# A change to a kernel

A Trainium2 kernel in raw Bass. Each change is traced through the code before it is run; then its result is given, and at the end why.

## The inputs

From the reference program:

~~~python
D_MODEL = 1024
BATCH = 1
SEQ = 256
DEPTH = 2
GRID_W = 64
CTX_LEN = 256
FNET_GROUPS = 4
FNET_GROUP_DIM = 128
FNET_WIDTH = FNET_GROUPS * FNET_GROUP_DIM
NA_HEADS = 8
NA_HEAD_DIM = 64
NA_WIDTH = NA_HEADS * NA_HEAD_DIM
NA_KH = 8
NA_KW = 16
NA_SCALE = NA_HEAD_DIM ** -0.5
MLA_HEADS = 8
MLA_Q_LORA = 256
MLA_KV_LORA = 128
MLA_NOPE_DIM = 64
MLA_ROPE_DIM = 32
MLA_V_DIM = 64
MLA_WIDTH = MLA_HEADS * MLA_V_DIM
MLA_SCALE = (MLA_NOPE_DIM + MLA_ROPE_DIM) ** -0.5
ATTN_BLOCK = 128
ROPE_BASE = 10000.0
N_BRANCH = 3
BRANCH_DIM = 512
FFN_HIDDEN = -(-8 * D_MODEL // (3 * 256)) * 256
NORM_EPS = 1e-5
DEEPNORM_ALPHA = (2 * DEPTH) ** 0.25
DEEPNORM_BETA = (8 * DEPTH) ** -0.25
IN_SIZES = (FNET_WIDTH, NA_WIDTH, NA_WIDTH, NA_WIDTH, MLA_Q_LORA, MLA_KV_LORA, MLA_ROPE_DIM, N_BRANCH * D_MODEL)
IN_DIM = int(sum(IN_SIZES))
IN_OFFSETS = [int(v) for v in np.cumsum(IN_SIZES)[:-1]]
N_MIXERS = 2
N_LAYERS_A = (DEPTH + N_MIXERS - 1) // N_MIXERS
LRU_WIDTH = D_MODEL
def setup_inputs(seed=0):
    out = dict(first_inputs(seed))
    for name, value in second_inputs(seed + 1).items():
        if name != "x":
            out[name + "_2"] = value
    return out
def setup_inputs(seed=0):
    import zlib
    import numpy as np
    out = dict(_drawn_inputs(seed))
    spreads = {}
    factors = {'c_ctx': 3.597,
     'b_mod': 3.173,
     'mla_q_norm_g': 8.0,
     'mla_kv_norm_g': 8.0,
     'w_qr': 4.685,
     'na_rpb': 8.0,
     'norm_mix_g_2': 3.459,
     'lru_b_y_2': 8.0,
     'lru_b_in_2': 6.433,
     'lru_conv_b_2': 5.9,
     'lru_b_a_2': 8.0,
     'lru_b_x_2': 8.0,
     'lru_b_out_2': 22.759,
     'norm_ffn_g_2': 3.703,
     'pool_scale_2': 4.201}
    for name, (base, spread) in spreads.items():
        noise = np.random.default_rng([zlib.crc32(name.encode()), seed]).standard_normal(out[name].shape)
        drawn = base * np.exp(spread * noise) if base else spread * noise
        out[name] = jnp.asarray(drawn.astype(out[name].dtype))
    for name, factor in factors.items():
        out[name] = (out[name] * factor).astype(out[name].dtype)
    return out
~~~

## The kernel

This version passes the check below. Parts that the changes do not touch are left out, as marked.

~~~python
from contextlib import ExitStack
import numpy as np
import concourse.bass as bass
from concourse import mybir
F32 = mybir.dt.float32
F32R = mybir.dt.float32r
ALU = mybir.AluOpType
ACT = mybir.ActivationFunctionType
AX = mybir.AxisListType
P = 128
D = 1024
KT = D // P
SEQ = 256
CTX = 256
TOK = SEQ + CTX
GRID_W = 64
HEADS = 8
# ... lines 18 to 25 left out
RPB_RUN = 5 * 31 + GRID_W
# ... lines 27 to 29 left out
C_POOL = C_DFT + 256 + 512 + 512
C_ALL = C_POOL + 4 * SEQ
# ... lines 32 to 48 left out
    inv = 10000.0 ** (-np.arange(8, dtype=np.float64) / 8)
    ang = np.concatenate([(pos // GRID_W)[:, None] * inv, (pos % GRID_W)[:, None] * inv], 1)
    for half in range(2):
# ... lines 52 to 71 left out
    for half in range(2):
        rows = slice(half * P, half * P + P)
        at = C_DFT + 256 + half * SEQ
# ... lines 75 to 86 left out
    def __init__(self, eng, sems, own, dry=False):
# ... lines 88 to 100 left out
    def at(self, name, further=0):
        return self.value(name, self.start[name] + further)
    def own(self, name):
        return self.value(name, self.count[name])
    def up(self, name, by=1):
        assert name in self.names, name
        self.count[name] += by
        return self.sems[name]
OWN = {
# ... lines 110 to 120 stand in the diff
    offset = [16512]
    def sb(name, shape, dt=F32, at=None):
        size = 4
        for s in shape[1:]:
# ... lines 125 to 130 left out
    X = sb("X", [P, KT, TOK])
    AH_AT = offset[0]
    AH = sb("AH", [P, KT, TOK], F32R)
# ... lines 134 to 140 left out
    YH = sb("YH", [P, 4, TOK], F32R)
    YL = sb("YL", [P, 4, TOK], F32R)
    MACC = sb("MACC", [P, KT, TOK])
    VEC = sb("VEC", [P, 4, P])
# ... lines 145 to 149 left out
    DER = sb("DER", [P, 12, KT])
    SM = sb("SM", [P, 16])
    REG = offset[0]
    def reg(name, at, shape, dt=F32):
        return sb(name, shape, dt, at=REG + 4 * at)
# ... lines 155 to 178 left out
    S1 = reg("S1", 10240, [P, TOK])
# ... lines 180 to 189 left out
    VROWS = reg("VROWS", 8192, [P, 4, P])
    GB = reg("GB", 0, [P, KT, SEQ])
    XR = reg("XR", 2048, [P, KT, 260])
    XC = reg("XC", 4128, [P, KT, SEQ])
    LA = reg("LA", 6176, [P, KT, SEQ])
    LT = reg("LT", 8224, [P, KT, SEQ])
    GI = reg("GI", 10272, [P, KT, SEQ])
    PA = reg("PA", 2048, [P, KT, SEQ])
    PS1 = reg("PS1", 4096, [P, KT, SEQ + 16])
    PS2 = reg("PS2", 6272, [P, KT, SEQ + 16])
    PINV = reg("PINV", 8448, [P, 4, SEQ])
    OUTT = reg("OUTT", 2048, [P, KT, SEQ])
    OUTS = reg("OUTS", 4096, [P, 2, D])
    assert offset[0] + 53248 <= 229344, offset[0]
    PS = [stack.enter_context(nc.psum_tensor(f"ps{b}", [P, 512], F32)) for b in range(8)]
    sem = {n: stack.enter_context(nc.semaphore(n)) for names in OWN.values() for n in names}
    Y8H, Y8L = (y[:, :, :].rearrange("p a b -> p (a b)").rearrange("p (k n) -> p k n", k=KT) for y in (YH, YL))
    IDENT = CON[:, C_ID:C_ID + P]
# ... lines 208 to 232 left out
        def at(self, K):
            return self.chunk if not self.per_turn or K.turn is None else K.turn * self.per_turn + self.chunk
# ... lines 235 to 246 left out
                e.wait_ge(sem["side_added"], K.at("side_added", j))
# ... lines 248 to 254 left out
        def act(self, e, K, j):
            e.wait_ge(sem["side_rows"], K.at("side_rows", j + 1))
            e.activation(MODROW[:, :], PS[4][:, :], ACT.Copy).then_inc(K.up("side_row_copied"), 1)
# ... lines 258 to 276 left out
    class Unit:
# ... lines 278 to 282 left out
        tokens = (0, TOK)
        nxt = None
        loaded = False
        ready = None
# ... lines 287 to 305 left out
        def sp(self, e, K):
            if not self.loaded:
                self.load(e, K)
            if self.side:
                self.side.sp(e, K, 0)
# ... lines 311 to 313 left out
                    e.wait_ge(sem["weight_low"], K.at("weight_low", 2 * p - 6))
# ... lines 315 to 335 left out
        def pe(self, e, K):
            waited = -1
            if self.side and self.by_k:
                self.side.pe_rows(e, K, 0)
            for m, k in self.order():
                if self.side and (m, k) == (1, 0) and not self.by_k:
                    self.side.pe_rows(e, K, 0)
                if self.side and (m, k) == (3, 0) and not self.by_k:
                    self.side.pe_turn(e, K, 0)
                c0, c1 = self.wide(m)
                ps = PS[m][:, 0:c1 - c0]
                xh, xl = self.moving(m, k, c0, c1)
                if k == 0:
# ... lines 349 to 358 stand in the diff
                if k == self.kt - 1:
                    ins.then_inc(K.up("products"), 1)
            if self.side and self.by_k:
                self.side.pe_turn(e, K, 0)
            fa, fd = K.s("act_read"), K.s("dve_read")
            for m in range(4):
                if self.read[m] == "a":
                    fa += 1
                    K.bank[m] = ("act_read", fa)
# ... lines 368 to 373 stand in the diff
            return 4 if self.hold else m + 1
        def act(self, e, K):
            for m in range(4):
                if self.side and not self.hold and m == (0 if self.by_k else 1):
                    self.side.act(e, K, 0)
                e.wait_ge(sem["products"], K.at("products", self.freed(m)))
# ... lines 380 to 384 left out
        def dve(self, e, K):
            for m in range(4):
                if self.nxt:
                    self.nxt.split_dve(e, K, m)
                e.wait_ge(sem["products"], K.at("products", m + 1))
                self.read_dve(e, K, m)
                if m == 3 and self.side:
                    self.side.dve(e, K, 0)
        def pool(self, e, K):
            pass
# ... lines 395 to 402 left out
        def sp(self, e, K):
            self.unit.load(e, K)
# ... lines 405 to 407 left out
        def act(self, e, K):
            for m in range(4):
                self.unit.split_act(e, K, m, 1)
        def dve(self, e, K):
            for m in range(4):
                self.unit.split_dve(e, K, m)
# ... lines 414 to 427 left out
    class Gelu(Copied):
        def read_act(self, e, K, m):
            i = self.tile0 + m
            e.activation(GB[:, i, :], PS[m][:, 0:SEQ], ACT.Gelu_apprx_tanh, bias=vec("lru_b_y_2", i)) \
                .then_inc(K.up("act_read"), 1)
# ... lines 433 to 437 left out
                e.wait_ge(sem["weight_low"], K.at("weight_low", m - 3))
# ... lines 439 to 453 left out
    class Branch(Columns):
# ... lines 455 to 457 left out
        def read_dve(self, e, K, m):
# ... lines 459 to 461 left out
            e.wait_ge(sem["act_read"], K.at("act_read", -4 + m + 1))
            if self.b == 0:
                e.tensor_tensor(acc, ps, gate, ALU.mult).then_inc(K.up("dve_read"), 1)
                return
            tmp = HT[:, m % 2, c0:c1]
            e.tensor_tensor(tmp, ps, gate, ALU.mult).then_inc(K.up("dve_read"), 1)
            e.wait_ge(sem["dve_read"], K.own("dve_read"))
            e.tensor_tensor(acc, acc, tmp, ALU.add).then_inc(K.up("dve_done"), 1)
            e.wait_ge(sem["dve_done"], K.own("dve_done"))
            if self.b == 2:
                e.tensor_copy(HH[:, i, c0:c1], acc).then_inc(K.up("dve_done"), 1)
                e.wait_ge(sem["dve_done"], K.own("dve_done"))
                e.tensor_tensor(HL[:, i, c0:c1], acc, HH[:, i, c0:c1].bitcast(F32), ALU.subtract) \
                    .then_inc(K.up("hidden_low"), 1)
    def stats_pool(e, K, first, tiles, c0, c1, mean, ready):
        for n, k in enumerate(tiles):
            e.wait_ge(sem[ready], K.at(ready, n + 1))
            z = X[:, k, c0:c1]
            if first and n == 0:
                if mean:
                    e.tensor_copy(S1[:, c0:c1], z).then_inc(K.up("pool_done"), 1)
                e.tensor_tensor(S2[:, c0:c1], z, z, ALU.mult).then_inc(K.up("pool_done"), 1)
                e.wait_ge(sem["pool_done"], K.own("pool_done"))
            else:
                if mean:
                    e.tensor_tensor(S1[:, c0:c1], S1[:, c0:c1], z, ALU.add).then_inc(K.up("pool_done"), 1)
                e.tensor_tensor(SQ[:, c0:c1], z, z, ALU.mult).then_inc(K.up("pool_done"), 1)
                e.wait_ge(sem["pool_done"], K.own("pool_done"))
                e.tensor_tensor(S2[:, c0:c1], S2[:, c0:c1], SQ[:, c0:c1], ALU.add).then_inc(K.up("pool_done"), 1)
                e.wait_ge(sem["pool_done"], K.own("pool_done"))
    class Residual(Columns):
        read = "dddd"
        stats = True
        def read_dve(self, e, K, m):
            i = self.tile0 + m
            c0, c1 = self.tokens
            if self.bias:
# ... lines 499 to 501 left out
                e.wait_ge(sem["dve_done"], K.own("dve_done"))
                e.tensor_tensor(X[:, i, 0:SEQ], X[:, i, 0:SEQ], tmp, ALU.add).then_inc(K.up("dve_read"), 1)
# ... lines 504 to 508 left out
        def dve(self, e, K):
            if self.first and self.stats and K.turn is not None:
                e.wait_ge(sem["pool_done"], K.at("pool_done"))
            if self.prep:
                self.prep(e, K)
            super().dve(e, K)
        def pool(self, e, K):
            if self.stats:
                c0, c1 = self.tokens
                stats_pool(e, K, self.first, range(self.tile0, self.tile0 + 4), c0, c1, self.mean,
                           "dve_read")
# ... lines 520 to 529 left out
                e.wait_ge(sem["dve_read"], K.at("dve_read", m - 1))
# ... lines 531 to 537 left out
            e.wait_ge(sem["act_read"], K.at("act_read", j + 1))
            e.tensor_tensor(HT[:, j, c0:c1], PS[m][:, 0:c1 - c0], SG[:, j, c0:c1], ALU.mult).then_inc(K.up("dve_read"), 1)
            e.wait_ge(sem["dve_read"], K.own("dve_read"))
            e.tensor_copy(HH[:, h, c0:c1], HT[:, j, c0:c1]).then_inc(K.up("dve_done"), 1)
            e.wait_ge(sem["dve_done"], K.own("dve_done"))
            e.tensor_tensor(HL[:, h, c0:c1], HT[:, j, c0:c1], HH[:, h, c0:c1].bitcast(F32), ALU.subtract) \
                .then_inc(K.up("hidden_low"), 1)
            e.wait_ge(sem["hidden_low"], K.own("hidden_low"))
    class UpSquared(Columns):
        read = "dddd"
        tokens = (0, SEQ)
# ... lines 549 to 552 left out
            e.wait_ge(sem["act_read"], K.at("act_read", m + 1))
# ... lines 554 to 556 left out
            e.wait_ge(sem["dve_read"], K.own("dve_read"))
            e.tensor_copy(HH[:, h, 0:SEQ], ht).then_inc(K.up("dve_done"), 1)
            e.wait_ge(sem["dve_done"], K.own("dve_done"))
            e.tensor_tensor(HL[:, h, 0:SEQ], ht, HH[:, h, 0:SEQ].bitcast(F32), ALU.subtract).then_inc(K.up("hidden_low"), 1)
# ... lines 561 to 565 left out
        ready = ("hidden_low", True)
# ... lines 567 to 571 left out
    class Norm:
        def __init__(self, tokens=(0, TOK), mean=True, write_x=True, to="a", eps=LN_EPS, stats=False, prep=None,
                     g=None, b=None, sc=None, sh=None, split=False):
# ... lines 575 to 578 left out
        def sp(self, e, K):
            pass
# ... lines 581 to 586 left out
                e.wait_ge(sem["pool_done"], K.at("pool_done"))
            else:
                e.wait_ge(sem["dve_done"], K.at("dve_done"))
# ... lines 590 to 603 left out
                e.tensor_scalar(MU[:, c0:c1], PS[4][:, 0:n], 1.0 / D, None, ALU.mult).then_inc(K.up("dve_done"), 1)
                e.wait_ge(sem["dve_done"], K.own("dve_done"))
                e.tensor_tensor(var, MU[:, c0:c1], MU[:, c0:c1], ALU.mult).then_inc(K.up("dve_done"), 1)
                e.wait_ge(sem["dve_done"], K.own("dve_done"))
                e.scalar_tensor_tensor(out=var, in0=PS[5][:, 0:n], scalar=1.0 / D, in1=var, op0=ALU.mult,
                                       op1=ALU.subtract).then_inc(K.up("dve_done"), 1)
                e.wait_ge(sem["dve_done"], K.own("dve_done"))
                e.tensor_scalar(var, var, 0.0, self.eps, ALU.max, ALU.add).then_inc(K.up("var_done"), 1)
            else:
                e.tensor_scalar(var, PS[5][:, 0:n], 1.0 / D, self.eps, ALU.mult, ALU.add).then_inc(K.up("var_done"), 1)
            e.wait_ge(sem["root_done"], K.at("root_done", 1))
# ... lines 615 to 621 left out
            e.wait_ge(sem["dve_done"], K.own("dve_done"))
# ... lines 623 to 628 left out
                    e.tensor_tensor(t, X[:, k, c0:c1], MU[:, c0:c1], ALU.subtract).then_inc(K.up("dve_done"), 1)
                    e.wait_ge(sem["dve_done"], K.own("dve_done"))
                    e.tensor_tensor(t, t, RSTD[:, c0:c1], ALU.mult).then_inc(K.up("centred"), 1)
                else:
                    e.tensor_tensor(t, X[:, k, c0:c1], RSTD[:, c0:c1], ALU.mult).then_inc(K.up("centred"), 1)
# ... lines 634 to 638 left out
                    e.wait_ge(sem["modulated"], K.at("modulated", k + 1))
                    a = A32[:, k % 2, c0:c1]
                    e.tensor_copy(AH[:, k, c0:c1], a).then_inc(K.up("dve_done"), 1)
                    e.wait_ge(sem["dve_done"], K.own("dve_done"))
# ... lines 643 to 646 left out
            e.wait_ge(sem["var_done"], K.at("var_done", 1))
            e.activation(VAR[:, c0:c1], VAR[:, c0:c1], ACT.Sqrt).then_inc(K.up("root_done"), 1)
        def act(self, e, K):
# ... lines 650 to 652 left out
            for k in range(KT):
                e.wait_ge(sem["centred"], K.at("centred", k + 1))
                t = NT[:, k % 2, c0:c1]
                if self.write_x:
                    e.activation(X[:, k, c0:c1], t, ACT.Identity, bias=self.b(k), scale=self.g(k)) \
                        .then_inc(K.up("x_normed"), 1)
                if self.to == "a":
                    if k >= 2:
                        e.wait_ge(sem["input_low"], K.at("input_low", k - 1))
                    src = t
                    if self.write_x:
                        e.wait_ge(sem["x_normed"], K.own("x_normed"))
                        src = X[:, k, c0:c1]
                    for s, c in enumerate(range(c0, c1, SEQ)):
                        last = c + SEQ == c1
                        at = c - c0
                        e.activation(A32[:, k % 2, c:c + SEQ], src[:, at:at + SEQ], ACT.Identity,
                                     bias=self.sh(s, k), scale=self.sc(s, k)) \
                            .then_inc(K.up("modulated" if last else "act_done"), 1)
                if self.to == "pool":
                    e.activation(PA[:, k, :], t, ACT.Identity, bias=self.sh(0, k), scale=self.sc(0, k)) \
                        .then_inc(K.up("x_normed"), 1)
                if self.to == "out":
                    e.activation(OUTT[:, k, :], t, ACT.Copy, scale=self.g(k)).then_inc(K.up("x_normed"), 1)
        def pool(self, e, K):
            if self.stats:
                c0, c1 = self.tokens
                e.wait_ge(sem["sums_done"], K.at("sums_done", 1))
                stats_pool(e, K, True, range(KT), c0, c1, False, "x_normed")
    class Spread:
        def __init__(self, norm):
            self.norm = norm
        def sp(self, e, K):
            pass
# ... lines 687 to 689 left out
        def act(self, e, K):
            self.norm.act_root(e, K)
        def dve(self, e, K):
            self.norm.dve_spread(e, K)
    class Load:
        def sp(self, e, K):
            pass
        pe = dve = pool = sp
    class LoadTransform(Load):
        def act(self, e, K):
            e.wait_ge(sem["input_low"], K.at("input_low"))
            if K.s("products"):
                e.wait_ge(sem["products"], K.at("products"))
                e.wait_ge(sem["hidden_low"], K.at("hidden_low"))
            e.dma_start(DFT[:, :], const[:, C_DFT:C_DFT + 1280]).then_inc(K.up("constants_loaded", 16), 16)
# ... lines 705 to 707 left out
        def act(self, e, K):
            e.wait_ge(sem["dve_read"], K.at("dve_read"))
            e.wait_ge(sem["products"], K.at("products"))
            flat = A["na_rpb"].rearrange("l h a b -> (l h a b)")
            for r in range(2):
                first = flat.offset + self.layer * 3720 + 464 - (10 - r) * 31 - 15 - 63
                src = bass.AP(flat.tensor, first, [[1, GRID_W], [465, HEADS], [1, RPB_RUN]])
                e.dma_start(RPB[64 * r:64 * r + 64, :, :], src).then_inc(K.up("rpb_loaded", 16), 16)
# ... lines 716 to 718 left out
        def act(self, e, K):
            e.wait_ge(sem["side_rows"], K.at("side_rows"))
            w_uq, w_qr = (A[n][self.layer].rearrange("(k p) (h c) -> p k h c", p=P, h=HEADS) for n in ("w_uq", "w_qr"))
            for k in range(2):
                e.dma_start(W96[:, k, :, 0:64], w_uq[:, k]).then_inc(K.up("latent_w_loaded", 16), 16)
                e.dma_start(W96[:, k, :, 64:96], w_qr[:, k]).then_inc(K.up("latent_w_loaded", 16), 16)
            e.dma_start(WUK, A["w_uk"][self.layer]).then_inc(K.up("latent_w_loaded", 16), 16)
            e.dma_start(WUV, A["w_uv"][self.layer]).then_inc(K.up("latent_w_loaded", 16), 16)
    class LoadWindows(Load):
        def act(self, e, K):
            e.wait_ge(sem["dve_read"], K.at("dve_read"))
            e.wait_ge(sem["products"], K.at("products"))
            e.wait_ge(sem["hidden_low"], K.at("hidden_low"))
            src = const[:, C_POOL:C_ALL].rearrange("p (g n) -> p g n", g=4)
            e.dma_start(PINV[:, :, :], src).then_inc(K.up("constants_loaded", 16), 16)
# ... lines 734 to 736 left out
        def sp(self, e, K):
            pass
        pool = sp
        def pe(self, e, K):
            e.wait_ge(sem["act_read"], K.at("act_read"))
            e.wait_ge(sem["constants_loaded"], K.at("constants_loaded"))
# ... lines 743 to 750 left out
                            e.wait_ge(sem["branch_low"], K.at("branch_low", 2 * (s - 1) + 2))
# ... lines 752 to 786 left out
        def dve(self, e, K):
            for s in range(self.streams):
                for gp in range(2):
                    e.wait_ge(sem["branch_high"], K.at("branch_high", 2 * s + gp + 1))
                    y = slice(2 * gp, 2 * gp + 2), slice(s * SEQ, (s + 1) * SEQ)
                    e.tensor_tensor(YL[:, y[0], y[1]], PS[4 + gp][:, :].rearrange("p (g n) -> p g n", g=2),
                                    YH[:, y[0], y[1]].bitcast(F32), ALU.subtract).then_inc(K.up("branch_low"), 1)
    class Bias:
        def sp(self, e, K):
            pass
        pe = act = pool = sp
        def dve(self, e, K):
            e.wait_ge(sem["rpb_loaded"], K.at("rpb_loaded"))
            e.wait_ge(sem["act_read"], K.at("act_read"))
            for h in range(HEADS):
                base = RPB[:, h, 0:RPB_RUN]
                skew = bass.AP(base.tensor, base.offset + RPB_RUN - 1, [list(base.ap[0]), [-31, 6], [-1, GRID_W]])
                win = CON[:, C_WIN:C_WIN + GRID_W].unsqueeze(1).to_broadcast([P, 6, GRID_W])
                e.tensor_tensor(BIAS[:, h, :, :], skew, win, ALU.min).then_inc(K.up("bias_done"), 1)
# ... lines 806 to 809 left out
        def sp(self, e, K):
            pass
# ... lines 812 to 823 left out
            e.wait_ge(sem["act_read"], K.at("act_read"))
            if self.kind == "mla":
                e.wait_ge(sem["queries_copied"], K.at("queries_copied"))
                e.wait_ge(sem["rotated_done"], K.at("rotated_done"))
# ... lines 828 to 841 left out
                e.wait_ge(sem["probs_ready"], K.at("probs_ready", n + 1))
# ... lines 843 to 853 left out
                    e.wait_ge(sem["branch_low"], K.at("branch_low", pair - 1))
# ... lines 855 to 880 left out
                e.wait_ge(sem["max_done"], K.at("max_done", n + 1))
# ... lines 882 to 947 left out
        def sp(self, e, K):
            pass
# ... lines 950 to 1059 left out
        def sp(self, e, K):
            e.dma_start(XIN[:, 0:2, :], A["x"][0].rearrange("(t p) d -> p t d", p=P)) \
                .then_inc(K.up("tokens_loaded", 16), 16)
            e.dma_start(XIN[:, 2:4, :], A["ctx"][0].rearrange("(t p) d -> p t d", p=P)) \
                .then_inc(K.up("tokens_loaded", 16), 16)
            e.wait_ge(sem["dve_done"], K.at("dve_done", 1))
            self.vectors(e, K, VECTORS[13:], "vectors_loaded")
# ... lines 1067 to 1122 left out
        def pool(self, e, K):
            pass
    class EarlySides:
        places = (SIDE, EARLY1, EARLY2, EARLY3)
        def sp(self, e, K):
            for j in range(4):
                e.dma_start(self.places[j][:, :, :], rows(wmod[0])[:, :, j * 512:(j + 1) * 512]) \
                    .then_inc(K.up(f"chunk{j}_loaded", 16), 16)
        def act(self, e, K):
            for j in range(4):
                e.wait_ge(sem["side_rows"], K.at("side_rows", j + 1))
                if j:
                    e.wait_ge(sem["side_turned"], K.at("side_turned", j))
                e.activation(MODROW[:, :], PS[4 + 2 * (j % 2)][:, :], ACT.Copy).then_inc(K.up("side_row_copied"), 1)
# ... lines 1137 to 1145 left out
        def pe(self, e, K):
# ... lines 1147 to 1160 left out
            for j in range(4):
# ... lines 1162 to 1164 left out
                if j:
                    e.wait_ge(sem["side_added"], K.at("side_added", j))
# ... lines 1167 to 1172 left out
            K.bank[5] = ("side_added", K.s("side_added") + 4)
        def pool(self, e, K):
            pass
    DIMS = {1: "a -> a", 2: "a b -> (a b)", 3: "a b c -> (a b c)"}
# ... lines 1177 to 1215 stand in the diff
        def read_act(self, e, K, m):
            i = self.tile0 + m
            e.activation(XR[:, i, 3:3 + SEQ], PS[m][:, 0:SEQ], ACT.Identity, bias=vec("lru_b_in_2", i)) \
                .then_inc(K.up("act_read"), 1)
        def read_dve(self, e, K, m):
            i = self.tile0 + m
            if i == 0:
                e.memset(XR[:, :, 0:3], 0.0).then_inc(K.up("dve_done"), 1)
                e.wait_ge(sem["dve_done"], K.own("dve_done"))
            e.wait_ge(sem["act_read"], K.at("act_read", m + 1))
# ... lines 1226 to 1229 left out
            for t in range(1, 4):
                e.scalar_tensor_tensor(out=xc, in0=XR[:, i, t:t + SEQ], scalar=vec("lru_conv_w_2", 8 * t + i),
                                       in1=xc, op0=ALU.mult, op1=ALU.add).then_inc(K.up("dve_done"), 1)
                e.wait_ge(sem["dve_done"], K.own("dve_done"))
            e.tensor_copy(Y8H[:, i, :], xc).then_inc(K.up("dve_done"), 1)
            e.wait_ge(sem["dve_done"], K.own("dve_done"))
            e.tensor_tensor(Y8L[:, i, :], xc, Y8H[:, i, :].bitcast(F32), ALU.subtract).then_inc(K.up("hidden_low"), 1)
# ... lines 1237 to 1247 stand in the diff
            i = 4 * self.u + m
            e.activation(self.dst[:, i, :], PS[m][:, 0:SEQ], ACT.Sigmoid, bias=vec(self.bias, i)) \
                .then_inc(K.up("act_read"), 1)
    class PoolBlocks(Blocks, Residual):
        read = "dddd"
        src = Blocks.src
    class Pooling:
        def sp(self, e, K):
            pass
        pe = pool = act = sp
        def dve(self, e, K):
            e.memset(PS1[:, :, 0:16], 0.0).then_inc(K.up("dve_done"), 1)
            e.wait_ge(sem["dve_done"], K.own("dve_done"))
            e.memset(PS2[:, :, 0:16], 0.0).then_inc(K.up("dve_done"), 1)
            e.wait_ge(sem["dve_done"], K.own("dve_done"))
            e.wait_ge(sem["x_normed"], K.at("x_normed"))
            e.wait_ge(sem["constants_loaded"], K.at("constants_loaded"))
            last = 16 + SEQ
            src = None
            for g in range(4):
                lag, lo = 1 << g, 2 * g
                a = PA if g == 0 else (PS1, PS2)[(g + 1) % 2]
                o = (PS1, PS2)[g % 2]
                if g == 0:
                    e.tensor_copy(PS2[:, :, 16:last], PA[:, :, :]).then_inc(K.up("dve_done"), 1)
                    e.wait_ge(sem["dve_done"], K.own("dve_done"))
                    a = PS2
                e.tensor_tensor(o[:, lo:8, 16:last], a[:, lo:8, 16:last], a[:, lo:8, 16 - lag:last - lag],
                                ALU.add).then_inc(K.up("dve_done"), 1)
                e.wait_ge(sem["dve_done"], K.own("dve_done"))
                inv = PINV[:, g, :].unsqueeze(1).to_broadcast([P, 2, SEQ])
                e.tensor_tensor(o[:, lo:lo + 2, 16:last], o[:, lo:lo + 2, 16:last], inv, ALU.mult) \
                    .then_inc(K.up("dve_done"), 1)
                e.wait_ge(sem["dve_done"], K.own("dve_done"))
                e.tensor_tensor(PA[:, lo:lo + 2, :], o[:, lo:lo + 2, 16:last], PA[:, lo:lo + 2, :],
                                ALU.subtract).then_inc(K.up("dve_done"), 1)
                e.wait_ge(sem["dve_done"], K.own("dve_done"))
                e.tensor_copy(Y8H[:, lo:lo + 2, :], PA[:, lo:lo + 2, :]).then_inc(K.up("dve_done"), 1)
                e.wait_ge(sem["dve_done"], K.own("dve_done"))
                e.tensor_tensor(Y8L[:, lo:lo + 2, :], PA[:, lo:lo + 2, :], Y8H[:, lo:lo + 2, :].bitcast(F32),
                                ALU.subtract).then_inc(K.up("hidden_low"), 1)
                e.wait_ge(sem["hidden_low"], K.own("hidden_low"))
    class Finish:
        def pool(self, e, K):
            pass
        def pe(self, e, K):
            for b in range(4):
                reader, count = K.bank[b]
                e.wait_ge(sem[reader], K.value(reader, count))
            e.wait_ge(sem["x_normed"], K.at("x_normed"))
            for t in range(2):
                for half in range(2):
                    for j in range(4):
                        ins = e.transpose(PS[2 * t + half][:, j * P:(j + 1) * P],
                                          OUTT[:, 4 * half + j, t * P:(t + 1) * P], IDENT)
                    ins.then_inc(K.up("x_turned"), 1)
        def dve(self, e, K):
            for n in range(0, 4, 2):
                e.wait_ge(sem["x_turned"], K.at("x_turned", n + 1))
                e.tensor_copy(OUTS[:, n // 2, 0:512], PS[n][:, :]).then_inc(K.up("copied_out"), 1)
        def act(self, e, K):
            for n in range(1, 4, 2):
                e.wait_ge(sem["x_turned"], K.at("x_turned", n + 1))
                e.activation(OUTS[:, n // 2, 512:1024], PS[n][:, :], ACT.Copy).then_inc(K.up("act_done"), 1)
        def sp(self, e, K):
            for t in range(2):
                e.wait_ge(sem["copied_out"], K.at("copied_out", t + 1))
                e.wait_ge(sem["act_done"], K.at("act_done", t + 1))
                e.dma_start(out[0].rearrange("(t p) d -> p t d", p=P)[:, t, :], OUTS[:, t, :]) \
                    .then_inc(K.up("out_done", 16), 16)
            e.wait_ge(sem["out_done"], K.at("out_done", 32))
    class LruConst:
        def sp(self, e, K):
            pass
# ... lines 1322 to 1345 left out
        def act(self, e, K):
            e.wait_ge(sem["lambda_done"], K.at("lambda_done", 1))
            e.activation(DER[:, 8, :], DER[:, 8, :], ACT.Exp, scale=-1.0).then_inc(K.up("silu_done"), 1)
# ... lines 1349 to 1390 left out
    for l in range(2):
# ... lines 1392 to 1406 left out
        def merge(b):
            for half in range(2):
# ... lines 1409 to 1411 left out
                seq.append(Branch(w=A["w_branch"][l][b], cols=(half * 512, half * 512 + 256), tokens=tok, b=b,
                                  half=half, ready=("branch_low", False)))
        merge(0)
        seq.append(Copied(w=wi[l], cols=(512, 768), tokens=tok, side=next_side(it), scale=NA_SCALE,
                          dst=lambda m, N=N: NQ[:, m, 0:N]))
        seq.append(Copied(w=wi[l], cols=(1024, 1280), side=next_side(it), dst=lambda m: NK[:, m, :]))
        seq.append(LoadRpb(l))
        seq.append(Values(w=wi[l], cols=(1536, 1792), side=next_side(it)))
        seq.append(Bias())
        seq.append(Attention("na", streams))
        merge(1)
# ... lines 1423 to 1428 stand in the diff
        merge(2)
        for half in range(2):
            seq.append(Residual(w=A["w_out"][l], cols=(half * 512, half * 512 + 256), tokens=tok, rhs=(HH, HL),
                                ready=("hidden_low", True), late=4 if half == 0 else 0, side=next_side(it), tile0=4 * half, first=half == 0,
                                scale=lambda s, i: DER[:, 4 + s, i:i + 1], prep=prep_gain(l, 2, streams) if half == 0 else None))
        seq.append(Norm(tokens=tok, g=lambda k: DER[:, 0, k:k + 1], b=lambda k: DER[:, 1, k:k + 1],
                        sc=lambda s, k: DER[:, 2 + s, k:k + 1], sh=lambda s, k, l=l: mod(l, 3, s, k),
                        prep=prep_ln("ln1_g", "ln1_b", 8 * l, ALPHA, l, 4, streams)))
        assert next(it, None) is None, "a modulation chunk has no place"
        def down(krow, kt, half, per, side, last):
            return Down(w=A["w_ffn_down"][l], cols=(half * 512, half * 512 + 256), tokens=tok, krow=krow, kt=kt,
                        rhs_count=kt, per_turn=per, side=side, tile0=4 * half, first=half == 0, stats=last, late=0 if half else 2,
                        scale=lambda s, i: DER[:, 4 + s, i:i + 1],
# ... lines 1442 to 1455 left out
    def rms(gname, row, mat, chunk, **kw):
        return Norm(tokens=lat, mean=False, write_x=False, eps=RMS_EPS, sc=lambda s, k: DER[:, 2, k:k + 1],
                    sh=lambda s, k: mod(mat, chunk, 2, k), prep=prep_rms(gname, row, mat, chunk + 1), **kw)
    def mlp(layer):
        w1, w2 = A["ffn_w1_2"][layer], A["ffn_w2_2"][layer]
        def part(base, per, first, last=False):
            units = [UpSquared(by_k=first and u == 0, w=w1, cols=(base * P + 512 * u, base * P + 512 * u + 256), per_turn=per * P, h0=4 * u,
                               ready=("input_low", True)) for u in range(2)]
            units += [Down(w=w2, cols=(half * 512, half * 512 + 256), tokens=lat, krow=base, kt=8, per_turn=per,
                           tile0=4 * half, first=half == 0, stats=last, mean=False, rhs_count=8,
                           late=0 if half else 4,
                           scale=lambda s, i: mod(2 + layer, 5, 2, i)) for half in range(2)]
            return units
        seq.extend(part(0, 0, True))
# ... lines 1470 to 1485 stand in the diff
    seq.append(rms("norm_mix_g_2", 8, 3, 0, to="pool"))
    seq.append(LoadWindows())
    seq.append(Pooling())
    pool_units = [PoolBlocks(w=A["pool_w_2"][0], u=u, tile0=4 * u, first=u == 0, mean=False, prep=prep_pool if u == 0 else None,
                             scale=lambda s, i: DER[:, 3, i:i + 1]) for u in range(2)]
    seq += pool_units
    seq.append(rms("norm_ffn_g_2", 8, 3, 3))
# ... lines 1493 to 1574 left out
def kernel(**inputs):
# ... lines 1576 to 1587 left out
    const = nc.dram_tensor("in_constants", (P, C_ALL), F32, kind="ExternalInput").ap()
# ... lines 1589 to 1592 left out
~~~

## The check

Each version is built for the chip and then run in the instruction-level simulator with its race detector on. The run must end, and the outputs must be finite and agree with the reference within bounds. A version can fail by a data race, a semaphore race, a deadlock, NaN or inf, wrong values, a read of memory that it has not written, or a refusal by the build. The simulator fills memory that was never written with NaN and refuses most reads of bytes that still belong to an earlier tile.

## Change 1, to the kernel above

~~~diff
--- before.py
+++ after.py
@@ -110,11 +110,11 @@
     "sp": ["pair0_loaded", "pair1_loaded", "tokens_loaded", "vectors_loaded", "chunk0_loaded", "chunk1_loaded",
            "chunk2_loaded", "chunk3_loaded", "side_loaded", "out_done"],
     "act": ["weight_high", "act_read", "side_row_copied", "act_done", "x_normed", "modulated", "root_done", "exp_done", "turned_copied", "branch_high", "features_copied", "queries_copied", "constants_loaded",
-            "rpb_loaded", "latent_w_loaded", "silu_done", "decay_done"],
-    "dve": ["weight_low", "dve_read", "side_added", "dve_done", "centred", "input_low", "one_minus_a2", "max_done", "probs_ready", "branch_low", "keys_copied", "hidden_low", "var_done", "rotated_done",
+            "rpb_loaded", "latent_w_loaded", "silu_done", "decay_done", "decay_squared"],
+    "dve": ["weight_low", "dve_read", "side_added", "dve_done", "centred", "input_low", "one_minus_a2", "scanned", "max_done", "probs_ready", "branch_low", "keys_copied", "hidden_low", "var_done", "rotated_done",
             "lambda_done", "bias_done", "latent_normed", "copied_out"],
     "pe": ["products", "side_rows", "side_turned", "sums_done", "scores_done", "probs_turned", "values_done", "features_done", "tokens_done", "squares_summed", "qkv_done", "rotary_done", "x_turned", "vectors_turned"],
-    "pool": ["pool_done"],
+    "pool": ["pool_done", "gated_done"],
 }
 def build(nc, A, out, const):
     stack = ExitStack()
@@ -349,10 +349,11 @@
                     e.wait_ge(sem["weight_low"], K.at("weight_low", m - 3))
                     reader, count = K.bank[m]
                     e.wait_ge(sem[reader], K.value(reader, count))
-                if k > waited and self.ready:
+                part = self.part(m, k)
+                if part > waited and self.ready:
                     producer, per_k = self.ready
-                    e.wait_ge(sem[producer], K.at(producer, k + 1 - self.rhs_count if per_k else 0))
-                    waited = k
+                    e.wait_ge(sem[producer], K.at(producer, part + 1 - self.rhs_count if per_k else 0))
+                    waited = part
                 e.matmul(ps, SH[:, m, k, :], xh, start=k == 0, stop=False)
                 e.matmul(ps, SH[:, m, k, :], xl, start=False, stop=False)
                 ins = e.matmul(ps, SL[:, m, k, :], xh, start=False, stop=k == self.kt - 1)
@@ -368,6 +369,8 @@
                 else:
                     fd += 1
                     K.bank[m] = ("dve_read", fd)
+        def part(self, m, k):
+            return k
         def moving(self, m, k, c0, c1):
             return self.rhs[0][:, k, c0:c1], self.rhs[1][:, k, c0:c1]
         def freed(self, m):
@@ -1177,39 +1180,59 @@
     class Lru:
         def sp(self, e, K):
             pass
-        pe = pool = sp
+        pe = sp
         def act(self, e, K):
             e.wait_ge(sem["lambda_done"], K.at("lambda_done"))
             e.wait_ge(sem["act_read"], K.own("act_read"))
+            for half in (range(0, 4), range(4, 8)):
+                for k in half:
+                    e.activation(LT[:, k, :], LA[:, k, :], ACT.Tanh, scale=DER[:, 7, k:k + 1]) \
+                        .then_inc(K.up("act_done"), 1)
+                e.wait_ge(sem["act_done"], K.own("act_done"))
+                for k in half:
+                    e.activation(LA[:, k, :], LA[:, k, :], ACT.Exp, scale=DER[:, 6, k:k + 1]) \
+                        .then_inc(K.up("decay_done"), 1)
+                for k in half:
+                    e.wait_ge(sem["decay_done"], K.at("decay_done", k + 1))
+                    e.activation(XR[:, k, 0:SEQ], LA[:, k, :], ACT.Square).then_inc(K.up("decay_squared"), 1)
+                for k in half:
+                    e.wait_ge(sem["one_minus_a2"], K.at("one_minus_a2", k + 1))
+                    e.activation(LT[:, k, :], LT[:, k, :], ACT.Sqrt).then_inc(K.up("root_done"), 1)
+        def pool(self, e, K):
             for k in range(KT):
-                e.activation(LT[:, k, :], LA[:, k, :], ACT.Tanh, scale=DER[:, 7, k:k + 1]).then_inc(K.up("act_done"), 1)
-            e.wait_ge(sem["act_done"], K.own("act_done"))
+                e.wait_ge(sem["act_read"], K.at("act_read", k - 7))
+                e.tensor_tensor(GI[:, k, :], GI[:, k, :], XC[:, k, :], ALU.mult).then_inc(K.up("gated_done"), 1)
+        def dve(self, e, K):
+            for half in (range(0, 4), range(4, 8)):
+                for k in half:
+                    e.wait_ge(sem["decay_squared"], K.at("decay_squared", k + 1))
+                    e.scalar_tensor_tensor(out=LT[:, k, :], in0=XR[:, k, 0:SEQ], scalar=1.0, in1=LT[:, k, :], op0=ALU.add,
+                                           op1=ALU.mult).then_inc(K.up("one_minus_a2"), 1)
+                for k in half:
+                    e.wait_ge(sem["root_done"], K.at("root_done", k + 1))
+                    e.wait_ge(sem["gated_done"], K.at("gated_done", k + 1))
+                    e.tensor_tensor(GI[:, k, :], GI[:, k, :], LT[:, k, :], ALU.mult).then_inc(K.up("dve_done"), 1)
+                    e.wait_ge(sem["dve_done"], K.own("dve_done"))
+                    e.tensor_tensor_scan(XC[:, k, :], LA[:, k, :], GI[:, k, :], 0.0, ALU.mult, ALU.add) \
+                        .then_inc(K.up("scanned"), 1)
+    class LruOut:
+        def sp(self, e, K):
+            pass
+        pe = sp
+        def pool(self, e, K):
             for k in range(KT):
-                e.activation(LA[:, k, :], LA[:, k, :], ACT.Exp, scale=DER[:, 6, k:k + 1]).then_inc(K.up("decay_done"), 1)
-            e.wait_ge(sem["one_minus_a2"], K.at("one_minus_a2", 1))
-            e.activation(LT[:, :, :], LT[:, :, :], ACT.Sqrt).then_inc(K.up("decay_done"), 1)
+                e.wait_ge(sem["scanned"], K.at("scanned", k - 7))
+                if k >= 4:
+                    e.wait_ge(sem["act_read"], K.at("act_read", k - 7))
+                e.tensor_tensor(XC[:, k, :], XC[:, k, :], GB[:, k, :], ALU.mult).then_inc(K.up("gated_done"), 1)
+        def act(self, e, K):
+            e.wait_ge(sem["products"], K.at("products"))
+            for k in range(KT):
+                e.wait_ge(sem["gated_done"], K.at("gated_done", k + 1))
+                e.activation(AH[:, k, 0:SEQ], XC[:, k, :], ACT.Copy).then_inc(K.up("modulated"), 1)
         def dve(self, e, K):
-            e.wait_ge(sem["act_read"], K.at("act_read"))
-            e.tensor_tensor(GI[:, :, :], GI[:, :, :], XC[:, :, :], ALU.mult).then_inc(K.up("dve_done"), 1)
-            e.wait_ge(sem["dve_done"], K.own("dve_done"))
-            e.wait_ge(sem["decay_done"], K.at("decay_done", KT))
-            e.tensor_tensor(XC[:, :, :], LA[:, :, :], LA[:, :, :], ALU.mult).then_inc(K.up("dve_done"), 1)
-            e.wait_ge(sem["dve_done"], K.own("dve_done"))
-            e.scalar_tensor_tensor(out=LT[:, :, :], in0=XC[:, :, :], scalar=1.0, in1=LT[:, :, :], op0=ALU.add,
-                                   op1=ALU.mult).then_inc(K.up("one_minus_a2"), 1)
-            e.wait_ge(sem["one_minus_a2"], K.own("one_minus_a2"))
-            e.wait_ge(sem["decay_done"], K.at("decay_done", KT + 1))
-            e.tensor_tensor(GI[:, :, :], GI[:, :, :], LT[:, :, :], ALU.mult).then_inc(K.up("dve_done"), 1)
-            e.wait_ge(sem["dve_done"], K.own("dve_done"))
             for k in range(KT):
-                e.tensor_tensor_scan(XC[:, k, :], LA[:, k, :], GI[:, k, :], 0.0, ALU.mult, ALU.add) \
-                    .then_inc(K.up("dve_done"), 1)
-            e.wait_ge(sem["dve_done"], K.own("dve_done"))
-            e.tensor_tensor(XC[:, :, :], XC[:, :, :], GB[:, :, :], ALU.mult).then_inc(K.up("dve_done"), 1)
-            e.wait_ge(sem["dve_done"], K.own("dve_done"))
-            e.tensor_copy(AH[:, :, 0:SEQ], XC[:, :, :]).then_inc(K.up("dve_done"), 1)
-            e.wait_ge(sem["dve_done"], K.own("dve_done"))
-            for k in range(KT):
+                e.wait_ge(sem["modulated"], K.at("modulated", k + 1))
                 e.tensor_tensor(AL[:, k, 0:SEQ], XC[:, k, :], AH[:, k, 0:SEQ].bitcast(F32), ALU.subtract) \
                     .then_inc(K.up("input_low"), 1)
     class Conv(Copied):
@@ -1237,11 +1260,13 @@
     class Blocks(Columns):
         kt = 2
         tokens = (0, SEQ)
-        ready = ("hidden_low", False)
+        ready = ("hidden_low", True)
         def src(self, K, p):
             return rows(self.w[2 * self.u + p])
+        def part(self, m, k):
+            return 2 * (2 * self.u + m // 2) + k
         def moving(self, m, k, c0, c1):
-            i = 2 * (2 * self.u + m // 2) + k
+            i = self.part(m, k)
             return Y8H[:, i, :], Y8L[:, i, :]
     class GateBlocks(Blocks):
         def read_act(self, e, K, m):
@@ -1423,6 +1448,8 @@
         small = Compressed(w=wi[l], cols=(2048, 2304), offs=(0, P, 0, 64), tokens=tok,
                        dst=lambda m, N=N: (CQ[:, 0, 0:N], CQ[:, 1, 0:N], CKV[:, :], KR[:, :])[m])
         seq.append(LoadLatentWeights(l))
+        if l == 1:
+            seq.append(LruConst())
         seq.append(small)
         seq.append(Latent(l, N))
         seq.append(Attention("mla", streams))
@@ -1470,16 +1497,16 @@
         seq.append(("loop", 2, part(8, 8, False)))
         seq.extend(part(24, 0, False, True))
     seq.append(rms("norm_mix_g_2", 0, 2, 0))
-    for half in range(2):
-        seq.append(Gelu(w=A["lru_w_y_2"][0], cols=(half * 512, half * 512 + 256), tokens=lat, ready=("input_low", True),
-                        tile0=4 * half, by_k=half == 0))
-    seq += [Conv(w=A["lru_w_in_2"][0], cols=(half * 512, half * 512 + 256), tokens=lat, tile0=4 * half) for half in range(2)]
+    seq += [Conv(w=A["lru_w_in_2"][0], cols=(half * 512, half * 512 + 256), tokens=lat, tile0=4 * half,
+                 ready=("input_low", True), by_k=half == 0) for half in range(2)]
+    gelu = [Gelu(w=A["lru_w_y_2"][0], cols=(half * 512, half * 512 + 256), tokens=lat, tile0=4 * half)
+            for half in range(2)]
+    seq.append(gelu[0])
     seq += [GateBlocks(w=A["lru_w_a_2"][0], u=u, dst=LA, bias="lru_b_a_2") for u in range(2)]
     seq += [GateBlocks(w=A["lru_w_x_2"][0], u=u, dst=GI, bias="lru_b_x_2") for u in range(2)]
-    seq.append(LruConst())
-    seq.append(Lru())
+    seq += [Lru(), gelu[1], LruOut()]
     seq += [Residual(w=A["lru_w_out_2"][0], cols=(half * 512, half * 512 + 256), tokens=lat, tile0=4 * half,
-                     first=half == 0, mean=False, bias="lru_b_out_2", ready=("input_low", True),
+                     first=half == 0, mean=False, bias="lru_b_out_2", ready=("input_low", True), by_k=half == 0,
                      scale=lambda s, i: mod(2, 2, 2, i)) for half in range(2)]
     seq.append(rms("norm_ffn_g_2", 0, 2, 3))
     mlp(0)
~~~

### Trace

1. Hunks, in order.
 - OWN: adds `decay_squared` (act), `scanned` (dve), `gated_done` (pool).
 - `Unit.pe`: the ready wait is now indexed by `part` instead of `k`.
 - `def part`: returns `k` by default.
 - Lru: rewritten, in two halves on ACT and DVE and in one loop over the tiles on Pool, over LT, LA, XR, GI and XC. New LruOut takes XC, GB, AH and AL.
 - Blocks: `ready` becomes `("hidden_low", True)`, and `part` gives tile numbers 0..7 of Y8H/Y8L.
 - l == 1: LruConst moves ahead of the mla attention (DER 6, 7, 8).
 - Sequence: Conv first, then gelu[0], gates, Lru, gelu[1], LruOut, Residual with `by_k`.

2. New semaphores. Each is raised by the engine whose list holds it: Square on ACT, scan on DVE, products on Pool. Three more names are few against the 256 semaphores on the core, of which some are reserved. Nothing wrong here.

3. `part` for ordinary Columns. It returns `k`, so `part + 1 - self.rhs_count` equals the old expression. UpSquared and `Residual(... rhs=(HH, HL), ready=("hidden_low", True))`, units without an explicit `rhs_count`, follow producers that raise eight times. Branch with b == 2 raises hidden_low once per tile, i = 0..7. Down passes `rhs_count=kt` itself. The default therefore acts as 8; its definition is left out.

4. Conv directly after Norm. Could ACT or DVE write XR while Norm still runs? Both wait for products first. With `by_k`, the first product needs k = 7, hence `input_low` 8, which follows Norm's last DVE write and, through `modulated`, its ACT reads. The memset of XR columns 0:3 also sits after `K.at("products", m + 1)`. Closed by those waits.

5. Gates with the new ready. Two Convs raise hidden_low 8 times, and gelu[0] none. At gate a, u = 0: m = 0 has parts 0, 1, waiting for start-7 and start-6; m = 2 has parts 2, 3, waiting for start-5 and start-4. u = 1 has parts 4..7, waiting for start-3..start. Tile i is the (i+1)-th raise, so the values match exactly. `waited` starts at -1 per unit and keeps the highest part waited for, so repeats are skipped properly.

6. Lru, first half. ACT waits `K.own("act_read")`, the last gate x read. That read followed products and therefore hidden_low 8, so Conv's DVE reads of XR are over before Square writes XR. Tanh reads LA and writes LT; `act_done` is waited before Exp overwrites LA. Square of k waits `decay_done` k+1. DVE waits `decay_squared` k+1, which follows the Tanh wait, and updates LT. Sqrt waits `one_minus_a2` k+1. DVE waits `root_done` k+1. Is there a cycle? For k = 0..3: ACT Square, DVE product, ACT Sqrt, DVE scan; then 4..7. Each wait points backward, so no deadlock.

7. Pool in Lru. `K.at("act_read", k - 7)`: the two gate x units raise 8, so k = 0 needs start-7, the first of them, and k = 7 needs start. GI[k] is written by then, and XC[k] by the chain of step 5. The scan overwrites XC[k] only after `gated_done` k+1, which covers Pool's read. The scan reads LA[k] after `root_done`, later than Exp's awaited end. GI and `dve_done` are waited before the scan. All operands are in SBUF, which GpSimd can reach.

8. LruOut. `scanned` k-7 covers XC[k]; for k = 4, `act_read` start-3 is gelu[1]'s first raise, which is tile 4 of GB. Tiles 0..3 of GB came from gelu[0], before the gate x reads that Pool already waited for. ACT writes AH after `products` at start, so gelu[1]'s matmuls have read AH and AL. DVE writes AL after `modulated` k+1. Residual then reads k after input_low k+1-8. These fit.

9. LruConst moved. `lambda_done` is raised there; Lru's wait at start is still met. The other printed users of DER take columns 0..5 (for example `DER[:, 4 + s]`), while 6 and 7 hold the decay values and 8 is used within LruConst; `prep_*` bodies are left out. No fault visible.

10. The other subclass of Blocks. `class PoolBlocks(Blocks, Residual)` is printed whole: `read = "dddd"`, `src = Blocks.src`. It takes `ready`, `part` and `moving` from Blocks, and its constructor call passes no `ready` and no `rhs_count`. How many raises does its producer give? Pooling raises hidden_low once per g:
 `e.tensor_tensor(Y8L[:, lo:lo + 2, :], ...).then_inc(K.up("hidden_low"), 1)` for g = 0..3, so 4 raises for 8 tiles.

 Let S be the count at PoolBlocks' start; Pooling begins at S-4.
 - u = 0, part 0: waits S-7. Part 1: S-6. Part 2: S-5. Part 3: S-4. All are reached before Pooling has raised anything.
 - u = 1, part 4: waits S-3, which is g = 0, while tile 4 is written by g = 2 (S-1). Part 5 waits S-2. Part 6 waits S-1, while tile 6 needs g = 3 (S). Part 7 waits S, correct.

 Before the change the wait was `K.at("hidden_low", 0)` = S, after all of Pooling.

11. Does anything else order PE behind Pooling? Pooling sets `pe = pool = act = sp`, an empty method, so PE does nothing there. The bank wait goes to `K.bank[0..3]`, set by the last Down to its `dve_read`, which DVE raised before Norm. The weight wait is `K.at("weight_low", m - 3)`, for raises made before the unit starts. The printed `self.nxt.split_dve(e, K, m)` does them inside the preceding unit, here the last Down of mlp(0), earlier than Pooling. The linking code is left out; only if this split sat after Pooling on DVE would u = 0 be ordered. With the printed scheme, PE is free after Norm's sums, while DVE still spreads and pools.

12. Consequence. The matmuls of PoolBlocks u = 0 read Y8H/Y8L tiles 0..3 while DVE's `tensor_copy(Y8H[:, lo:lo + 2, :], ...)` and Y8L subtraction have no order against them. Engines run in parallel and synchronise only by semaphores, as the Trainium skill's architecture overview states. Those bytes hold Conv's old data, so this is not an unwritten read; without a detector the values would be wrong.

13. Weighing. The LRU rewrite is consistent, and no deadlock was found in it. The shared `ready` change leaves PoolBlocks waiting for four raises too few. The race detector should meet the unordered Y8 access before the outputs are compared; wrong values come second. The left-out placement of the weight split is the main doubt. Forecast: a data race between PE's PoolBlocks reads and DVE's Pooling writes.

Verdict before the run: it fails with a data race (chance of passing: 8 in 100).

### Result

The version failed with a data race.

~~~text
RaceCondition: Single-core race (core 0)
WRITE(YH_57) without proper synchronization with prior op READ(YH_57) which is PE instruction #9802, but this WRITE is only synchronized with PE instructions through #9793.
Prior Instruction I-18716 :  PE Matmult out=[dt.float32@ps1_set:[[512, 128], [1, 256]]] in=[dt.float32r@YH_57_set:[[2048, 128], [1, 256]], dt.float32r@SL_53_set+1024:[[4096, 128], [1, 128]]] start_tensor_calc=False stop_tensor_calc=False tile_size=(128, 128) tile_position=(0, 0) 
Current Instruction I-7829 : DVE TensorCopy wait:S[dve_done]>=564 out=[dt.float32r@YH_57_set:[[2048, 128], [1, 512]]] in=[dt.float32@PA_111_set:[[2048, 128], [1, 512]]]  update:S[dve_done]++1
~~~

## Trying a fix

Step 10 found it. Matmul #9802 is PoolBlocks u = 0, m = 1, k = 0 reading tile 0 from `YH_57`; DVE's copy from `PA_111`, synchronized through #9793, is Pooling's g = 0 write. PoolBlocks needs its own whole-count wait; GateBlocks' per-tile wait matches Conv and stays.

~~~diff
--- before.py
+++ after.py
@@ -1275,4 +1275,5 @@
                 .then_inc(K.up("act_read"), 1)
     class PoolBlocks(Blocks, Residual):
+        ready = ("hidden_low", False)
         read = "dddd"
         src = Blocks.src
~~~

With `False` the offset is 0, so each PoolBlocks unit waits for all four Pooling raises before its first matmul. Those raises follow every Y8H and Y8L write, as before the change. The count is reachable because DVE reaches Pooling without PoolBlocks. GateBlocks keeps its per-tile wait. The reported race lies after the LRU code, so that likely holds; moved LruConst and wrong values later remain the doubt. Chance of passing: 90 in 100.

The patched version passed the check.

The run confirms that the whole-count wait removes the race and that no second fault stood behind it in the check; the patched version was not run on a chip. The patch cures the fault. It gives up any overlap of PoolBlocks' matmuls with Pooling, which the kernel before the change did not have either. Raising `hidden_low` once per tile in Pooling, in tile order and after both writes of the tile, is another possible mend. The moved `LruConst` passed too, though never tested alone.

## Why change 1 failed

A count per part orders a read only where the raise that it waits for follows the write of that part; a producer that raises once per part, in part order and after every write of the part, gives this if nothing else raises the semaphore before the unit. `PoolBlocks` inherits the wait from `Blocks`, but `Pooling` raises once per `g`. Before the change, the base class's `ready = ("hidden_low", False)` made PoolBlocks wait for all of them. A chip is harmed too: engines synchronise only through semaphores (the Trainium skill's architecture overview), so PE could multiply stale Y8 data.

The trace in hindsight. Step 10 decided it, with step 11 finding no printed wait that orders PE's u = 0 behind Pooling.

One phrase in step 13 is false: "waiting for four raises too few". That holds for part 0 only (S-7 against the needed S-3); parts 1 and 2 are three short, parts 3 and 4 two, parts 5 and 6 one, part 7 none.

Step 11's doubt about the left-out weight split is settled: the split did not order u = 0. Step 9 rested on unseen `prep_*` bodies, and step 3 on the left-out `rhs_count` default; the patched version passed with both as they are.

The wrong values of step 12 would be a consequence of this same fault.

To carry over. When a shared base class turns a wait for all raises into a count per tile, take every subclass and count its producer's raises: unless something else orders the read, the raise that each wait counts must follow the write of its part. One raise per part, in part order, after every write of the part and with no other raise of that semaphore before the unit, is enough; with fewer raises a wait may be met before its part is written.
